# A change to a kernel

A Trainium2 kernel in Tile. Each change is traced through the code before it is run; then its result is given, and at the end why.

## The inputs

From the reference program:

~~~python
D_MODEL = 1024
BATCH = 1
SEQ = 512
DEPTH = 1
DEC_BATCH = 8
DEC_SEQ = 1
PAST_LEN = 256
PAGE_SIZE = 128
HEAD_DIM = 64
DN_HEADS = 8
NSA_HEADS = 8
NSA_KV_HEADS = 2
NSA_GROUP = NSA_HEADS // NSA_KV_HEADS
DN_WIDTH = DN_HEADS * HEAD_DIM
NSA_WIDTH = NSA_HEADS * HEAD_DIM
MIX_WIDTH = DN_WIDTH + NSA_WIDTH
CONV_WIDTH = 4
DN_CONV_DIM = 3 * DN_WIDTH
DN_CHUNK = 64
CMP_BLOCK = 64
SEL_BLOCK = 64
TOP_N = 16
N_LOCAL_BLOCKS = 2
WINDOW = 512
CMP_HIDDEN = 128
Q_BLOCK = 128
NSA_KV_KINDS = 6
MEM_LEN = 256
MEM_HEADS = 4
MEM_HEAD_DIM = D_MODEL // MEM_HEADS
D_FF = 4 * D_MODEL
RMS_EPS = 1e-6
FORCE_SCORE = 1e3
NEG_INF = -1e30
ATTN_SCALE = HEAD_DIM ** -0.5
OFF_DN_QKV = 0
OFF_DN_Z = OFF_DN_QKV + DN_CONV_DIM
OFF_DN_B = OFF_DN_Z + DN_WIDTH
OFF_DN_A = OFF_DN_B + DN_HEADS
OFF_NSA_Q = OFF_DN_A + DN_HEADS
OFF_NSA_KV = OFF_NSA_Q + NSA_WIDTH
OFF_NSA_G = OFF_NSA_KV + NSA_KV_KINDS * NSA_KV_HEADS * HEAD_DIM
IN_COLS = OFF_NSA_G + 3 * NSA_HEADS
~~~

The reference program's inputs, by name, type and shape:

~~~text
x_prompt: float32 [1, 512, 1024]
x_sample: float32 [8, 1, 1024]
mem_prompt: float32 [1, 256, 1024]
cache_nsa_kv: float32 [1, 20, 128, 4, 2, 64]
cache_win_kv: float32 [1, 8, 256, 2, 2, 64]
cache_mem_kv: float32 [1, 8, 256, 2, 4, 256]
state_dn_conv: float32 [1, 8, 3, 1536]
state_dn_rec: float32 [1, 8, 8, 64, 64]
page_table: int32 [8, 2]
ln_mix: float32 [1, 1024]
w_in: float32 [1, 1024, 3368]
dn_conv_w: float32 [1, 4, 1536]
dn_a_log: float32 [1, 8]
dn_dt_bias: float32 [1, 8]
dn_norm: float32 [1, 64]
cmp_pe: float32 [1, 2, 64, 64]
cmp_w1: float32 [1, 2, 4096, 128]
cmp_b1: float32 [1, 2, 128]
cmp_w2: float32 [1, 2, 128, 64]
w_out: float32 [1, 1024, 1024]
ln_mem: float32 [1, 1024]
ln_memkv: float32 [1, 1024]
w_mem_q: float32 [1, 1024, 1024]
w_mem_kv: float32 [1, 1024, 2048]
w_mem_o: float32 [1, 1024, 1024]
ln_ffn: float32 [1, 1024]
w_up: float32 [1, 1024, 4096]
w_down: float32 [1, 4096, 1024]
ln_final: float32 [1024]
~~~

## The kernel

This version passes the check below. Parts that the changes do not touch are left out, as marked.

~~~python
from contextlib import ExitStack
import numpy as np
import concourse.bass as bass
from concourse import mybir
F32 = mybir.dt.float32
F32R = mybir.dt.float32r
BF16 = mybir.dt.bfloat16
I32 = mybir.dt.int32
AF = mybir.ActivationFunctionType
ALU = mybir.AluOpType
AX = mybir.AxisListType
TILE = dict(schedule_with_timeline_sim=True)
# ... lines 13 to 21 left out
def constants():
    c = np.zeros((128, C_COLS), np.float32)
    p = np.arange(128)[:, None]
    f = np.arange(128)[None, :]
# ... lines 26 to 29 left out
    c[:, C_CAU:C_CAU + 128] = np.where(f <= p, 0.0, NEG)
    c[:, C_I64:C_I64 + 64] = p % 64 == f[:, :64]
    q = p + 128 * np.arange(4)[None, :]
    ok = (64 * (np.arange(8) + 1) - 1)[None, None, :] <= q[:, :, None]
    c[:, C_CMPM:C_CMPM + 32] = ok.reshape(128, 32)
    c[:, C_CMPA:C_CMPA + 32] = np.where(ok, 0.0, NEG).reshape(128, 32)
    c[:64, C_HB:C_HB + 8] = p[:64] // 8 == np.arange(8)[None, :]
    c[:64, C_XB:C_XB + 8] = np.where(p[:64] // 8 == np.arange(8)[None, :], 0.0, NEG)
    c[:64, C_XC:C_XC + 32] = np.where(p[:64] // 8 == np.arange(32)[None, :] // 4, 0.0, NEG)
    c[:, C_PP] = np.arange(128)
# ... lines 40 to 47 left out
def win_columns():
    q0, k0, v0, z0, kv0 = 0, 512, 1024, 1536, 2576
    tiles = []
    for nm, base in (("k", k0), ("q", q0), ("v", v0)):
        tiles += [(f"{nm}{j}", dims(base + 128 * j)) for j in range(4)]
    tiles += [("ck", dims(kv0)), ("cv", dims(kv0 + 128)), ("sk", dims(kv0 + 256)), ("wk", dims(kv0 + 512)), ("sv", dims(kv0 + 384)), ("wv", dims(kv0 + 640))]
    for r in range(4):
        tiles.append((f"nq{r}", dims(2064 + 64 * r, 64) + dims(2064 + 64 * (r + 4), 64)))
    tiles += [(f"z{j}", dims(z0 + 128 * j)) for j in range(4)]
    return tiles
# ... lines 58 to 64 left out
def layout(i):
    a = {k: np.asarray(v) for k, v in i.items()}
    def fm(x):
        return x.T.reshape(8, 128, -1).transpose(1, 0, 2)
    def panels(w):
        k, n = w.shape
        return w.reshape(k // 1024, 8, 128, n // 128, 128).transpose(0, 3, 2, 1, 4)
    o = {"consts": constants()}
    xp, xs = a["x_prompt"][0], a["x_sample"][:, 0]
    o["xa"] = fm(xp[:256])
    o["xb"] = fm(np.concatenate([xp[256:], xs], 0))
    o["xm"] = fm(a["mem_prompt"][0])
    w = a["w_in"][0]
    o["w_in"] = np.stack([panels(w[:, c])[0, 0] for _, c in win_columns()])
    o["w_bag"] = w[:, bag_columns()].reshape(8, 128, 40).transpose(1, 0, 2)
    wo = a["w_out"][0]
    rows = list(range(512))
    for h in nsa_heads():
        rows += dims(512 + 64 * h, 64)
    o["w_out"] = panels(wo[rows])[0]
    o["w_mq"] = panels(a["w_mem_q"][0])[0]
    o["w_mo"] = panels(a["w_mem_o"][0])[0]
    o["w_mk"] = panels(a["w_mem_kv"][0][:, :1024])[0]
    o["w_mv"] = a["w_mem_kv"][0][:, 1024:].reshape(4, 2, 128, 2, 512).transpose(3, 0, 2, 1, 4)
    o["w_up"] = panels(a["w_up"][0])[0]
    o["w_dn"] = panels(a["w_down"][0])
# ... lines 91 to 94 left out
    al = np.tile(a["dn_a_log"][0][None, :], (128, 4))
    dt = np.tile(a["dn_dt_bias"][0][None, :], (128, 4))
    o["small"] = np.concatenate(
        g + [a["cmp_b1"][0].T, np.concatenate([dnn, dnn])[:, None], cw, cs, al, dt], 1)
# ... lines 99 to 102 left out
    npg = pages.shape[0]
# ... lines 104 to 106 left out
    o["pages"] = np.concatenate([cmp_, skt, sv], 1)
    o["page_table"] = np.tile(a["page_table"].reshape(1, 16), (128, 1))
    win = a["cache_win_kv"][0]
    o["wkt"] = win[:, :, 0].transpose(2, 3, 0, 1).reshape(128, 8, 256)
    o["wv"] = win[:, :, 1].reshape(8, 2, 128, 128).transpose(2, 0, 1, 3)
# ... lines 112 to 116 left out
    return {k: np.ascontiguousarray(v) for k, v in o.items()}
# ... lines 118 to 122 left out
def unlayout(r):
    y = np.concatenate([r["ya"], r["yb"]], 2).transpose(2, 1, 0).reshape(520, 1024)
    kv = r["kvp"].reshape(6, 2, 64, 520).transpose(3, 0, 1, 2)
    win_s = np.concatenate([r["win_s"].reshape(8, 255, 2, 2, 64), kv[512:, 4:][:, None]], 1)[None]
# ... lines 127 to 131 left out
    out = (
        y[:512].reshape(1, 512, 1024), y[512:].reshape(8, 1, 1024),
        kv[:512, :4].reshape(1, 1, 512, 4, 2, 64), kv[:512, 4:].reshape(1, 1, 512, 2, 2, 64),
        np.concatenate([mk, mv], 1).reshape(1, 1, 256, 2, 4, 256),
        cv[:3].reshape(1, 1, 3, 1536), rp,
        kv[512:, :4].reshape(1, 8, 1, 4, 2, 64), win_s,
        np.concatenate([cs, cv[3:].reshape(8, 1, 1536)], 1).reshape(1, 8, 3, 1536),
        r["rec_s"].transpose(2, 1, 0, 3).reshape(1, 8, 8, 64, 64),
    )
    return tuple(np.ascontiguousarray(x) for x in out)
class Build:
    def __init__(self, tc, I, O, dbg=None):
        self.tc, self.nc, self.I, self.O, self.dbg = tc, tc.nc, I, O, dbg
# ... lines 145 to 148 left out
    def mm(self, out, lhsT, rhs, start=True, stop=True):
        self.nc.tensor.matmul(out, lhsT, rhs, start=start, stop=stop, skip_group_check=True)
    def copy(self, out, in_):
        self.flip ^= 1
        if self.flip:
            self.nc.scalar.copy(out, in_)
        else:
            self.nc.vector.tensor_copy(out, in_)
    def transpose(self, out, in_):
        k = in_.shape[0]
        self.nc.tensor.transpose(out, in_, self.ident[:k, :k])
    def psum(self, tag):
        t = self.ps.tile([128, 512], F32, tag=tag, name=f"ps_{tag}", bufs=1 if tag in "om" else 2)
        return t
    def split(self, hi, lo, x):
        self.nc.scalar.copy(hi, x)
        self.nc.vector.tensor_tensor(lo, x, hi.bitcast(F32), op=ALU.subtract)
    def panel(self, src):
# ... lines 167 to 174 stand in the diff
    def mm3(self, out, ahi, alo, bhi, blo, start, stop):
        self.mm(out, ahi, bhi, start=start, stop=False)
        self.mm(out, ahi, blo, start=False, stop=False)
        self.mm(out, alo, bhi, start=False, stop=stop)
    def gemm(self, w, x, n, k0=8):
        hi, lo = w
        ps = self.psum("g")
        m = hi.shape[2]
# ... lines 183 to 189 stand in the diff
        ws = [(j, self.panel(panels[j])) for j in js]
        for h in range(2):
            for j, w in ws:
                done(j, h, self.gemm(w, xs[h], HN[h]))
    def ssq(self, acc, c, x, n, eng=None):
        nc = self.nc
        eng = eng or nc.gpsimd
        if c == 0:
            nc.scalar.activation(acc[:, :n], x, AF.Square)
# ... lines 199 to 201 left out
        eng.tensor_tensor(acc[:, :n], acc[:, :n], sq[:, :n], op=ALU.add)
    def rstd(self, acc, n, tag="t"):
        nc = self.nc
        ps = self.psum(tag)
        self.mm(ps[:, :n], self.ones[:], acc[:, :n])
# ... lines 207 to 210 left out
    def normed(self, x, n, r, gain, hi, lo):
        nc = self.nc
        for c in range(8):
            y = self.tp.tile([128, 264], F32, tag="xn", name="xn", bufs=3)
# ... lines 215 to 217 left out
            self.split(hi[:, c, :], lo[:, c, :], y[:, :n])
# ... lines 219 to 222 left out
    def run(self):
        tc, nc, I = self.tc, self.nc, self.I
        with ExitStack() as es:
            pool = lambda **k: es.enter_context(tc.tile_pool(**k))
            self.cp = pool(name="cp", bufs=1)
            self.xp = pool(name="xp", bufs=1)
            self.xnp = pool(name="xnp", bufs=1)
            self.wp = pool(name="wp", bufs=3)
            self.tp = pool(name="tp", bufs=2)
            self.ps = pool(name="ps", bufs=2, space=bass.MemoryType.PSUM)
            self.dp = pool(name="dp", bufs=1, space=bass.MemoryType.DRAM)
            self.setup()
            self.mixers()
            self.rest()
    def setup(self):
        nc, I, cp = self.nc, self.I, self.cp
# ... lines 239 to 241 left out
        for c in range(0, 8, 2):
            nc.sync.dma_start(self.xh[0][:, c:c + 2, :], I["xa"][:, c:c + 2, :])
        small = self.small = cp.tile([128, S_COLS], F32, name="small")
        nc.sync.dma_start(small[:], I["small"])
        for c in range(0, 8, 4):
            nc.sync.dma_start(self.xh[1][:, c:c + 4, :], I["xb"][:, c:c + 4, :])
        cst = self.cst = cp.tile([128, C_COLS], F32, name="cst")
        nc.sync.dma_start(cst[:], I["consts"])
# ... lines 250 to 259 left out
        self.xn = []
        for h in range(2):
            n = HN[h]
            acc = self.tp.tile([128, 264], F32, tag="ssq", name="ssq")
            for c in range(8):
                self.ssq(acc, c, self.xh[h][:, c, :], n, nc.vector)
            r = self.rstd(acc, n)
            hl = self.xhl(h)
            self.normed(self.xh[h], n, r, 0, *hl)
            self.xn.append(hl)
    def mixers(self):
        tc, nc, I, O = self.tc, self.nc, self.I, self.O
        with ExitStack() as es:
# ... lines 273 to 276 left out
            tiles = win_columns()
            names = [n for n, _ in tiles]
            panels = [I["w_in"][j] for j in range(len(tiles))]
            self.alloc_dn()
            self.zs = self.mp.tile([128, 4, 8], F32, name="zs")
            self.nq = self.mp.tile([128, 4, 520], F32, name="nq")
            self.nk = {b: self.mp.tile([128, 520], F32, name=f"nk{b}") for b in ("s", "w")}
            self.nv = {b: self.mp.tile([128, 4, 128], F32, name=f"nv{b}") for b in ("s", "w")}
            self.vnew = {b: self.mp.tile([8, 128], F32, name=f"vn{b}") for b in ("s", "w")}
            def done(j, h, ps):
                n = names[j]
                if n == "bag":
                    self.bag(h, ps)
                elif n in ("ck", "cv"):
                    self.cmp_tile("ck cv".split().index(n), h, ps)
                elif n[0] in "kqv" and n[1].isdigit():
                    self.dn_tile(n[0], int(n[1]), h, ps)
                elif n[0] == "z":
                    self.z_tile(int(n[1]), h, ps)
                elif n[:2] == "nq":
                    r = int(n[2])
                    t0 = 256 * h
                    nc.scalar.activation(self.nq[:, r, t0:t0 + HN[h]], ps, AF.Copy, scale=0.125)
                else:
# ... lines 301 to 309 stand in the diff
            self.cmp_hidden(0)
            self.cmp_blocks(1)
            run("q0", "q1")
            run("q2", "q3")
# ... lines 314 to 316 left out
            run("v0", "v1")
            run("v2", "v3")
            run("sk", "wk")
            run("sv", "wv")
            self.dn_samples()
            run("nq0", "nq1")
# ... lines 323 to 336 stand in the diff
        pg = mp.tile([128, 16], I32, name="pg")
        nc.sync.dma_start(pg[:], I["page_table"])
        self.idx = mp.tile([128, 16], I32, name="idx")
        nc.vector.tensor_scalar(self.idx[:], pg[:], 128.0, self.cst[:, C_PP:C_PP + 1], op0=ALU.mult, op1=ALU.add)
        self.w2 = mp.tile([128, 2, 64], F32, name="w2")
        nc.sync.dma_start(self.w2[:], I["w2"])
    def gather(self, out, k, off):
        self.nc.gpsimd.indirect_dma_start(
            out=out, out_offset=None, in_=self.I["pages"],
            in_offset=bass.IndirectOffsetOnAxis(ap=self.idx[:, k:k + 1], axis=0), element_offset=off)
    def cmp_tile(self, kind, h, ps):
        t0 = 256 * h
        if h == 0:
            self.kvt = getattr(self, "kvt", {})
            self.kvt[kind] = self.ap.tile([128, 520], F32, tag="kv", name="kv")
        self.copy(self.kvt[kind][:, t0:t0 + HN[h]], ps)
# ... lines 353 to 356 left out
    def cmp_blocks(self, kind):
        nc = self.nc
        kv = self.kvt[kind]
        G = self.G = self.xp.tile([128, 81, 32], F32, tag="x", name="G")
        src = kv[:, 0:512].rearrange("p (b k r) -> p b k r", b=8, r=2)
        for g in range(2):
            for par in range(2):
                self.copy(G[64 * par:64 * par + 64, 8 * g:8 * g + 8, :], src[64 * g:64 * g + 64, :, :, par])
        nc.gpsimd.dma_start(G[:, 16, :], self.I["pe"][kind])
        for k in range(16):
            self.gather(G[:, 17 + 4 * k:21 + 4 * k, :].rearrange("p a b -> p (a b)"), k, 128 * kind)
    def cmp_hidden(self, kind):
        nc, mp, ap, G = self.nc, self.mp, self.ap, self.G
        ps1 = self.psum("m")
        for q in range(4):
            w = self.wp.tile([128, 8, 128], F32, tag="raw", name="w1", bufs=2)
            nc.sync.dma_start(w[:], self.I["w1"][kind, q])
# ... lines 374 to 382 left out
        if kind == 0:
# ... lines 384 to 388 left out
            for g in range(2):
                p = slice(64 * g, 64 * g + 64)
# ... lines 391 to 405 left out
    def kv_tile(self, n, h, ps):
        nc, ap = self.nc, self.ap
        t0 = 256 * h
        br = n[0]
        kind = {"sk": 2, "sv": 3, "wk": 4, "wv": 5}[n]
        if n[1] == "k":
            dst = self.nk[br]
        else:
            if h == 0:
                self.kvt[kind] = ap.tile([128, 520], F32, tag="kv", name="kv")
            dst = self.kvt[kind]
        self.copy(dst[:, t0:t0 + HN[h]], ps)
# ... lines 418 to 420 left out
        if n[1] == "v":
# ... lines 422 to 424 left out
            self.copy(self.nv[br][:].rearrange("p c f -> p (c f)"), pt[:])
            pt = self.psum("t")
            self.transpose(pt[0:8, 0:128], dst[:, 512:520])
            self.copy(self.vnew[br][:], pt[0:8, 0:128])
# ... lines 429 to 434 left out
    def decay(self, out, x, dt, al, shape):
        nc = self.nc
        y = self.mp.tile(shape, F32, name=f"dy{shape[0]}")
        l = self.mp.tile(shape, F32, name=f"dl{shape[0]}")
# ... lines 439 to 441 left out
        nc.scalar.activation(l[:], l[:], AF.Ln, bias=self.eps[:shape[0], 1:2])
# ... lines 443 to 445 left out
    def bag(self, h, ps):
        nc, mp, sm = self.nc, self.mp, self.small
        if h == 0:
            self.bt = self.ap.tile([128, 520], F32, tag="pre", name="bt", bufs=3)[0:40]
        bt = self.bt
        self.copy(bt[:, 256 * h:256 * h + HN[h]], ps)
# ... lines 452 to 477 left out
        self.be = mp.tile([128, 2, 32], F32, name="be")
# ... lines 479 to 488 left out
    def alloc_dn(self):
        mp = self.mp
        self.qk = [mp.tile([128, 2, 2, 512], F32, tag=f"qk{i}", name=f"qk{i}") for i in range(2)]
        self.vt = mp.tile([128, 4, 512], F32, name="vt")
        self.kt = mp.tile([128, 4, 512], F32, name="kt")
        self.P = mp.tile([128, 4, 8, 128], F32, name="P")
# ... lines 495 to 500 left out
    def dn_tile(self, kind, j, h, ps):
        nc, ap, sm = self.nc, self.ap, self.small
        ct = {"q": 0, "k": 4, "v": 8}[kind] + j
        if h == 0:
            self.pre = getattr(self, "pre", {})
            pre = self.pre[ct] = ap.tile([128, 515], F32, tag="pre", name="pre", bufs=3)
            nc.gpsimd.memset(pre[:, 0:3], 0.0)
            nc.scalar.copy(pre[:, 3:259], ps)
            return
        pre = self.pre.pop(ct)
        nc.scalar.copy(pre[:, 259:515], ps[:, 0:256])
        nc.scalar.copy(self.cv[:, ct, 3:11], ps[:, 256:264])
        nc.gpsimd.tensor_copy(self.cv[:, ct, 0:3], pre[:, 512:515])
        acc = ap.tile([128, 512], F32, tag="acc", name="acc")
        w = lambda i: sm[:, S_CW + 4 * ct + i:S_CW + 4 * ct + i + 1]
        nc.scalar.activation(acc[:], pre[:, 0:512], AF.Copy, scale=w(0))
        for i in range(1, 4):
            nc.vector.scalar_tensor_tensor(acc[:], pre[:, i:i + 512], w(i), acc[:], op0=ALU.mult, op1=ALU.add)
        s = ap.tile([128, 512], F32, tag="sgm", name="sgm")
        nc.vector.tensor_scalar(s[:], acc[:], -43.0, None, op0=ALU.max)
        self.silu_gate(s[:], None)
        nc.gpsimd.tensor_tensor(acc[:], acc[:], s[:], op=ALU.mult)
        if kind == "v":
            src = acc[:]
        else:
            nc.scalar.activation(s[:], acc[:], AF.Square)
# ... lines 527 to 530 left out
            src = []
            for i in range(2):
                dst = self.qk[i][:, :, "qk".index(kind), 128 * j:128 * j + 128]
                src += [dst[:, 0], dst[:, 1]]
                c2 = lambda x: x[:, 256 * i:256 * i + 256].rearrange("p (c t) -> p c t", c=2)
                nc.vector.scalar_tensor_tensor(dst, c2(acc), 0.125 if kind == "q" else 1.0, c2(s), op0=ALU.mult, op1=ALU.mult)
# ... lines 537 to 539 left out
        for c in range(4):
            self.transpose(pt[:, 128 * c:128 * c + 128], src[c] if kind == "k" else src[:, 128 * c:128 * c + 128])
        pt = pt[:].rearrange("p (c f) -> p c f", c=4)
        if kind == "v":
            self.copy(self.vt[:, :, 128 * j:128 * j + 128], pt)
        else:
            sc = self.ex[:, 1, :, 2 * j:2 * j + 2].unsqueeze(3).to_broadcast([128, 4, 2, 64])
            nc.vector.tensor_tensor(self.kt[:, :, 128 * j:128 * j + 128].rearrange("p c (e d) -> p c e d", e=2),
                                    pt.rearrange("p c (e d) -> p c e d", e=2), sc, op=ALU.mult)
    def dn_decay(self):
        nc, ap, tri = self.nc, self.ap, self.cst[:, C_TRI:C_TRI + 128]
        t4 = tri.unsqueeze(1).to_broadcast([128, 4, 128])
        for c in range(4):
            for g in range(2):
                G = ap.tile([128, 4, 128], F32, tag="DT", name="GT")
# ... lines 555 to 557 left out
                dt = self.P[:, c, 4 * g:4 * g + 4, :]
                nc.scalar.activation(dt.rearrange("p h i -> p (h i)"), E[:], AF.Exp)
                nc.gpsimd.tensor_tensor(dt, dt, t4, op=ALU.mult)
    def dn_mats(self):
        nc, ap, P = self.nc, self.ap, self.P
        self.aqd = self.dp.tile([4, 128, 8, 128], F32, name="aqd")
        for c in range(4):
            AQ = ap.tile([128, 8, 128], F32, tag=("nb", "Xs")[c % 2], name="AQ", bufs=1)
            qT, kT = (self.qk[c // 2][:, c % 2, i, :] for i in range(2))
            for g in range(2):
                for e in range(2):
                    r = slice(64 * e, 64 * e + 64)
                    pk = self.psum("s")
                    for a in range(2):
                        t = slice(128 * (2 * g + a), 128 * (2 * g + a) + 128)
                        self.mm(pk[:, 128 * a:128 * a + 128], kT[r, t], kT[r, t])
                        self.mm(pk[:, 256 + 128 * a:384 + 128 * a], kT[r, t], qT[r, t])
                    hs = slice(4 * g + e, 4 * g + 4, 2)
                    nc.vector.tensor_tensor(AQ[:, hs, :], pk[:, 256:512].rearrange("p (a i) -> p a i", a=2), P[:, c, hs, :], op=ALU.mult)
                    for a in range(2):
                        h = 4 * g + 2 * a + e
                        nc.vector.scalar_tensor_tensor(P[:, c, h, :], pk[:, 128 * a:128 * a + 128], self.sg[:, c, h:h + 1],
                                                       P[:, c, h, :], op0=ALU.mult, op1=ALU.mult)
            nc.gpsimd.dma_start(self.aqd[c], AQ[:])
    def dn_solve(self):
        nc, ap = self.nc, self.ap
        P = self.P[:].rearrange("p c h i -> p (c h) i")
        nb = ap.tile([128, 32, 32], F32, tag="nb", name="nb", bufs=1)
        X = ap.tile([128, 32, 32], F32, tag="Xs", name="Xs", bufs=1)
        blk = [slice(32 * b, 32 * b + 32) for b in range(4)]
        for s in blk:
            nc.vector.transpose(nb[s], P[s, :, s].rearrange("p c i -> p i c"))
# ... lines 590 to 592 left out
        for j in range(31):
# ... lines 594 to 596 left out
            nc.gpsimd.tensor_tensor(tv, nb[:, j + 1:32, j].unsqueeze(2).to_broadcast([128, n, m]),
                                    X[:, j, 0:m].unsqueeze(1).to_broadcast([128, n, m]), op=ALU.mult)
            nc.gpsimd.tensor_tensor(X[:, j + 1:32, 0:m], X[:, j + 1:32, 0:m], tv, op=ALU.subtract)
        for s in blk:
            nc.vector.transpose(P[s, :, s].rearrange("p c i -> p i c"), X[s])
        self.X = X
    def dn_double(self):
        nc, ap, X = self.nc, self.ap, self.X
        P = self.P[:].rearrange("p c h i -> p (c h) i")
        blk = [slice(32 * b, 32 * b + 32) for b in range(4)]
        XB = ap.tile([128, 32, 32], F32, tag="nb", name="XB", bufs=1)
        for s in blk[:3]:
            nc.vector.transpose(XB[s].rearrange("p c j -> p j c"), X[s].rearrange("p i j -> p j i"))
        Y = ap.tile([64, 32, 32], F32, tag="Xs", name="Y", bufs=1)
        nc.scalar.copy(Y[0:32], XB[0:32])
        for k0 in (0, 16):
            for lo in (0, 64):
                pt, pu = self.psum("s"), self.psum("t")
                p, u = (t[:].rearrange("p (c i) -> p c i", c=16) for t in (pt, pu))
                ts = ap.tile([128, 16, 32], F32, tag="acc", name="ts")
                a, b = slice(lo, lo + 32), slice(lo + 32, lo + 64)
                for k in range(16):
                    self.mm(p[b, k, :], P[a, k0 + k, b], XB[a, k0 + k, :])
                self.copy(ts[b], p[b])
                for k in range(16):
                    self.mm(u[a, k, :], ts[b, k, :], P[b, k0 + k, b])
                    if lo == 0:
                        self.mm(u[b, k, :], P[b, k0 + k, b], ts[b, k, :])
                nc.vector.tensor_scalar(P[a, k0:k0 + 16, b], u[a], -1.0, None, op0=ALU.mult)
                if lo == 0:
                    nc.vector.tensor_scalar(Y[b, k0:k0 + 16, :], u[b], -1.0, None, op0=ALU.mult)
        for k1 in (0, 8, 16, 24):
            pt, pu = self.psum("s"), self.psum("t")
            p, u = (t[:].rearrange("p (c i) -> p c i", c=8) for t in (pt, pu))
            ts = ap.tile([128, 8, 64], F32, tag="acc", name="ts2")
            for k in range(8):
                self.mm(p[64:128, k, 0:32], P[0:64, k1 + k, 64:128], Y[0:64, k1 + k, :])
            for k in range(8):
                self.mm(p[64:128, k, 32:64], P[32:64, k1 + k, 64:128], XB[32:64, k1 + k, :])
            self.copy(ts[64:128], p[64:128])
            for k in range(8):
                self.mm(u[0:64, k, :], ts[64:128, k, :], P[64:128, k1 + k, 64:128])
            nc.vector.tensor_scalar(P[0:64, k1:k1 + 8, 64:128], u[0:64], -1.0, None, op0=ALU.mult)
    def head_norm(self, o, P, H, out):
        nc, ap = self.nc, self.ap
        q = ap.tile([128, 512], F32, tag="sgm", name="hq")
        qv = q[:P, 0:64 * H].rearrange("p (h d) -> p h d", h=H)
        m = ap.tile([128, 8], F32, tag="hm", name="hm", bufs=2)
        nc.gpsimd.tensor_tensor(qv, o, o, op=ALU.mult)
        nc.vector.tensor_reduce(m[:P, 0:H], qv, axis=AX.X, op=ALU.add)
        nc.scalar.activation(m[:P, 0:H], m[:P, 0:H], AF.Ln, bias=self.eps[:P, 0:1], scale=1.0 / 64)
        nc.scalar.activation(m[:P, 0:H], m[:P, 0:H], AF.Exp, scale=-0.5)
        nc.vector.tensor_tensor(out, o, m[:P, 0:H].unsqueeze(2).to_broadcast([P, H, 64]), op=ALU.mult)
    def dn_chain(self):
        nc, ap, mp = self.nc, self.ap, self.mp
# ... lines 652 to 656 left out
        def state(c):
            rr = self.vt[:, c, :]
            if c:
                qT, kT = (self.qk[c // 2][:, c % 2, i, :] for i in range(2))
                pk, pq = self.psum("s"), self.psum("t")
                for ps, x in ((pk, kT), (pq, qT)):
                    for p in range(4):
                        self.mm(ps[:, 128 * p:128 * p + 128], x[:, 128 * p:128 * p + 128], S[:, p, :])
                r = ap.tile([128, 512], F32, tag="pre", name="cr", bufs=3)
# ... lines 666 to 671 stand in the diff
                    nc.gpsimd.tensor_tensor(sv, sv, self.ex[r0, 2, c, e:8:2].unsqueeze(2).to_broadcast([64, 4, 64]), op=ALU.mult)
            pv = self.psum("s")
            for h in range(8):
# ... lines 675 to 680 stand in the diff
                self.mm(pu[p0:p0 + 64, 64 * (h // 2):64 * (h // 2) + 64], self.kt[:, c, 64 * h:64 * h + 64], v[:, 64 * h:64 * h + 64])
            for e in range(2):
                r0 = slice(64 * e, 64 * e + 64)
                sv = S[r0, :, 64 * e:64 * e + 64]
                uv = pu[r0, 0:256].rearrange("p (a d) -> p a d", a=4)
                if c:
                    nc.vector.tensor_tensor(sv, sv, uv, op=ALU.add)
                else:
                    nc.vector.tensor_copy(sv, uv)
            if c:
                q = qe[c] = ap.tile([128, 512], F32, tag="pre", name="cq", bufs=3)
                nc.vector.tensor_tensor(h8(q[:]), h8(pq[:]), bc(self.ex[:, 0, c, :]), op=ALU.mult)
        def output(c):
            AQ = ap.tile([128, 8, 128], F32, tag=("nb", "Xs")[c % 2], name="cAQ", bufs=1)
            nc.sync.dma_start(AQ[:], self.aqd[c])
            po = self.psum("o")
            for h in range(8):
                self.mm(po[:, 64 * h:64 * h + 64], AQ[:, h, :], vn[c][:, 64 * h:64 * h + 64])
            o = ap.tile([128, 512], F32, tag="sgm", name="co")
            if c:
                nc.vector.tensor_tensor(o[:], po[:], qe[c][:], op=ALU.add)
            else:
                nc.scalar.copy(o[:], po[:])
            self.head_norm(h8(o[:]), 128, 8, h8(o[:]))
            pt = self.psum("t")
# ... lines 706 to 739 stand in the diff
        w = sm[:, S_CW:S_CW + 48].rearrange("p (c j) -> p c j", j=4)
        nc.sync.dma_start(self.O["cs_o"], st[:, :, 1:3, :])
        nc.gpsimd.dma_start(self.O["cv_o"], self.cv[:])
        a = mp.tile([128, 12, 8], F32, name="sa")
# ... lines 744 to 771 left out
    def dn_state(self):
        nc, ap, mp = self.nc, self.ap, self.mp
        q, k, v, kb, dec = self.sample
        nc.sync.dma_start(self.vt[:], self.I["rec"].rearrange("p c b v -> p c (b v)"))
        po = mp.tile([128, 32], F32, name="so")
        i64 = self.cst[:, C_I64:C_I64 + 64].unsqueeze(1).to_broadcast([128, 8, 64])
        for c in range(4):
            R = self.vt[:, c, :].rearrange("p (b v) -> p b v", b=8)
            b8 = slice(8 * c, 8 * c + 8)
            bc = lambda x: x[:, b8].unsqueeze(2).to_broadcast([128, 8, 64])
            t1 = ap.tile([128, 8, 64], F32, tag="DT", name="st1")
            t2 = ap.tile([128, 8, 64], F32, tag="DT", name="st2")
            nc.gpsimd.tensor_tensor(t1[:], R, bc(kb), op=ALU.mult)
            nc.vector.tensor_tensor(t2[:], i64, bc(v), op=ALU.mult)
            nc.vector.tensor_tensor(t1[:], t1[:], t2[:], op=ALU.add)
# ... lines 787 to 789 left out
            nc.vector.tensor_tensor(t2[:], ps[:].rearrange("p (b v) -> p b v", b=8), bc(k), op=ALU.mult)
            nc.vector.tensor_tensor(R, R, t2[:], op=ALU.add)
            ps = self.psum("m")
            for b in range(8):
                for e in range(2):
                    r = slice(64 * e, 64 * e + 64)
                    self.mm(ps[r, b:b + 1], R[r, b, :], q[r, 8 * c + b:8 * c + b + 1])
            nc.vector.tensor_copy(po[:, b8], ps[:, 0:8])
        nc.gpsimd.dma_start(self.O["rec_s"].rearrange("p c b v -> p c (b v)"), self.vt[:])
        t = mp.tile([128, 32], F32, name="sot")
        nc.vector.tensor_tensor(t[:], po[:], po[:], op=ALU.mult)
        ps = self.psum("m")
# ... lines 802 to 804 left out
        nc.vector.tensor_tensor(po[:], po[:], t[:], op=ALU.mult)
        self.osm = mp.tile([128, 4, 8], F32, name="osm")
        nc.vector.scalar_tensor_tensor(self.osm[:].rearrange("p c b -> p (c b)"), po[:], self.small[:, S_DNN:S_DNN + 1],
                                       self.zs[:].rearrange("p c b -> p (c b)"), op0=ALU.mult, op1=ALU.mult)
    def nsa_cmp_prompt(self):
        nc, ap, mp = self.nc, self.ap, self.mp
        ps = self.psum("m")
        for qi in range(4):
            for r in range(4):
                self.mm(ps[:, 64 * qi + 16 * r:64 * qi + 16 * r + 16], self.nq[:, r, 128 * qi:128 * qi + 128], self.kcz[:])
# ... lines 815 to 822 left out
        nc.vector.tensor_tensor(sv, sv, mb, op=ALU.subtract)
# ... lines 824 to 828 left out
        nc.vector.tensor_tensor(m[:], m[:], self.sg[:, :, 16:40:3], op=ALU.mult)
        nc.vector.tensor_tensor(sv, sv, mb, op=ALU.mult)
        pt = self.psum("m")
        for qi in range(4):
# ... lines 833 to 839 stand in the diff
        kp = {}
        kpt = self.xp.tile([128, 2, 2, 2, 512], F32R, tag="x", name="kp")
        for x, br in enumerate("sw"):
            for g in range(2):
                t = kp[br, g] = kpt[:, x, g]
                src = self.nk[br][64 * g:64 * g + 64, 0:512]
                for rows in (lo_, up_):
                    nc.scalar.copy(t[rows, 0, :], src)
                for rows in (lo_, up_):
                    nc.vector.tensor_tensor(t[rows, 1, :], src, t[64 * g:64 * g + 64, 0, :].bitcast(F32), op=ALU.subtract)
        for r in range(4):
            qp = []
            for g in range(2):
                t = ap.tile([128, 512], F32R, tag=("pre", "acc")[g], name=f"qp{g}", bufs=3 - g)
                rows, oth = (lo_, up_) if g == 0 else (up_, lo_)
                src = self.nq[rows, r, 0:512]
                nc.scalar.copy(t[rows], src)
                nc.vector.tensor_tensor(t[oth], src, t[rows].bitcast(F32), op=ALU.subtract)
                qp.append(t)
            po = self.psum("o")
            for g in range(2):
                self.mm(po[64 * g:64 * g + 64, :], self.vcz[:, 2 * r + g, :], self.pc[:], True, False)
            for x, br in enumerate("sw"):
# ... lines 863 to 873 stand in the diff
                        self.mm(s[:, n - 128:n], self.idb[:], self.caub[:], False, True)
                        m = ap.tile([128, 2], F32, tag="am", name="am", bufs=4)
                        nc.vector.tensor_reduce(m[:, 0:1], s[:, 0:n], axis=AX.X, op=ALU.max, negate=True)
                        nc.scalar.activation(p[:, 0:n], s[:, 0:n], AF.Exp, bias=m[:, 0:1], accum_out=m[:, 1:2])
                        nc.vector.reciprocal(m[:, 1:2], m[:, 1:2])
                        gate = self.sg[:, qi, 16 + 3 * h + 1 + x:16 + 3 * h + 2 + x]
                        nc.vector.tensor_scalar(p[:, 0:n], p[:, 0:n], m[:, 1:2], gate, op0=ALU.mult, op1=ALU.mult)
                        pt = self.psum("t")
                        for j in range(qi + 1):
                            self.transpose(pt[:, 128 * j:128 * j + 128], p[:, 128 * j:128 * j + 128])
                        nc.scalar.copy(t[:, 0:n], pt[:, 0:n])
# ... lines 885 to 895 stand in the diff
            k = self.vt[:].rearrange("p c (b t) -> p c b t", b=2)
            v = [ap.tile([128, 4, 2, 128], F32, tag=("nb", "Xs")[i], name=f"vv{br}", bufs=1) for i in range(2)]
            if br == "w":
                nc.gpsimd.dma_start(k, self.I["wkt"].rearrange("p (c b) t -> p c b t", b=2))
                for i in range(2):
                    nc.gpsimd.dma_start(v[i][:], self.I["wv"][:, 4 * i:4 * i + 4])
            else:
                for b in range(8):
                    for p in range(2):
                        self.gather(k[:, b // 2, b % 2, 128 * p:128 * p + 128], 2 * b + p, 256)
                for b in range(8):
                    for p in range(2):
                        self.gather(v[b // 4][:, b % 4, p, :], 2 * b + p, 384)
            return k, v
        nc.sync.dma_start(self.O["win_s"], self.I["win"][:, 1:256, :])
# ... lines 911 to 915 left out
        for g in range(2):
            rows = slice(64 * g, 64 * g + 64)
            src = self.nq[rows, :, 512:520].rearrange("p r b -> p b r")
            nc.vector.tensor_copy(qa[rows, :, g:8:2], src)
            for b in range(8):
                nc.vector.tensor_copy(qz[rows, b, 8 * b + g:8 * b + 8:2], self.nq[rows, :, 512 + b])
# ... lines 922 to 933 left out
        po = self.psum("m")
        s = self.psum("s")
        self.mm(s[0:64, 0:32], qaf, self.kcs[:])
        e = ap.tile([64, 32], F32, tag="nc", name="ncm", bufs=1)
        nc.vector.tensor_tensor(e[:], s[0:64, 0:32], self.cst[0:64, C_XC:C_XC + 32], op=ALU.add)
        softmax(e[:], 0)
        pt = self.psum("t")
        self.transpose(pt[0:32, 0:64], e[:])
        nc.vector.tensor_copy(cm[:], pt[0:32, 0:64])
        self.mm(po[:, 0:64], self.vcs[:], cm[:], True, False)
        loaded = load("s")
        yield
        for x, br in enumerate("sw"):
            kt, vv = loaded
            s = self.psum("s")
            for b in range(8):
                self.mm(s[0:64, 0:256], qz[:, b, :], kt[:, b // 2, b % 2, :], b == 0, b == 7)
            self.mm(s[0:64, 256:264], qaf, self.nk[br][:, 512:520])
            e = ap.tile([64, 264], F32, tag="sgm", name="ns")
            nc.scalar.copy(e[:, 0:256], s[0:64, 0:256])
# ... lines 954 to 959 left out
            nc.vector.tensor_copy(big[:].rearrange("p a c -> p (a c)"), pt[:, 0:128])
            nc.vector.tensor_copy(new[:], pt[0:8, 128:192])
            self.mm(po[:, 0:64], self.vnew[br][:], new[:], False, False)
            for b in range(8):
                for p in range(2):
                    self.mm(po[:, 8 * b:8 * b + 8], vv[b // 4][:, b % 4, p, :], big[:, p, 8 * b:8 * b + 8], False, x + p == 2)
# ... lines 966 to 976 stand in the diff
        self.ssq(acc, c, xh[:, c, :], HN[h])
    def rest(self):
        tc, nc, I, O = self.tc, self.nc, self.I, self.O
        X = self.xp.tile([128, 8, 520], F32, tag="x", name="x2")
        self.xh = [X[:, :, 0:256], X[:, :, 256:520]]
        nc.sync.dma_start(self.xh[0], I["xa"])
        nc.sync.dma_start(self.xh[1], I["xb"])
        with ExitStack() as es:
# ... lines 985 to 987 left out
            accs = [self.tp.tile([128, 264], F32, tag="ssq", name="ssq") for _ in range(2)]
            self.gemm_pairs([I["w_out"][j] for j in range(8)], self.xs,
                            lambda j, h, ps: self.residual(self.xh[h], accs[h], j, h, ps))
            xs = self.next_norm(accs, 2)
# ... lines 992 to 995 left out
            self.gemm_pairs([I["w_mq"][j] for j in range(8)], xs, put)
            xs = [self.xhl(h) for h in range(2)]
            self.mem_samples(xs)
            accs = [self.tp.tile([128, 264], F32, tag="ssq", name="ssq") for _ in range(2)]
            self.gemm_pairs([I["w_mo"][j] for j in range(8)], xs,
                            lambda j, h, ps: self.residual(self.xh[h], accs[h], j, h, ps))
            xs = self.next_norm(accs, 3)
        with ExitStack() as es:
            pool = lambda **k: es.enter_context(tc.tile_pool(**k))
            self.ap = pool(name="ap3", bufs=2, reuse_waits="tile")
            for q in range(4):
                hs = [(self.ap.tile([128, 8, HN[h]], F32R, tag=f"hh{h}", name=f"hh{h}"),
                       self.ap.tile([128, 8, HN[h]], F32R, tag=f"hl{h}", name=f"hl{h}")) for h in range(2)]
                def up(j, h, ps):
# ... lines 1010 to 1014 left out
                    self.split(hs[h][0][:, j, :], hs[h][1][:, j, :], s[:, :n])
                self.gemm_pairs([I["w_up"][8 * q + j] for j in range(8)], xs, up)
                if q < 3:
                    dn = lambda j, h, ps: nc.vector.tensor_tensor(self.xh[h][:, j, :], self.xh[h][:, j, :], ps, op=ALU.add)
                else:
                    accs = [self.tp.tile([128, 264], F32, tag="ssq", name="ssq") for _ in range(2)]
                    dn = lambda j, h, ps: self.residual(self.xh[h], accs[h], j, h, ps)
                self.gemm_pairs([I["w_dn"][q, j] for j in range(8)], hs, dn)
            for h in range(2):
                n = HN[h]
                r = self.rstd(accs[h], n)
                for c in range(8):
                    y = self.tp.tile([128, 264], F32, tag="xn", name="y", bufs=3)
# ... lines 1028 to 1030 left out
    def next_norm(self, accs, gain):
        out = []
        for h in range(2):
# ... lines 1034 to 1036 left out
            out.append(hl)
        return out
    def mem_kv(self):
        nc, ap, mp, I = self.nc, self.ap, self.mp, self.I
        xm = [self.wp.tile([128, 4, 256], F32, tag="raw", name="xm", bufs=2) for i in range(2)]
        acc = self.tp.tile([128, 264], F32, tag="ssq", name="ssqm")
        for i in range(2):
            nc.sync.dma_start(xm[i][:], I["xm"][:, 4 * i:4 * i + 4])
        for c in range(8):
            self.ssq(acc, c, xm[c // 4][:, c % 4, :], 256)
        r = self.rstd(acc, 256, "g")
        hi, lo = (mp.tile([128, 8, 256], F32R, tag=f"qk{i}", name=f"xm{i}") for i in range(2))
        self.normed(xm, 256, r, 1, hi, lo)
        self.mkd = self.dp.tile([128, 8, 256], F32, name="mkd")
        self.mvd = self.dp.tile([256, 1024], F32, name="mvd")
        for j in range(8):
            ps = self.gemm(self.panel(I["w_mk"][j]), (hi, lo), 256)
            t = ap.tile([128, 256], F32, tag="kv", name="mkt")
            self.copy(t[:], ps)
            nc.gpsimd.dma_start(self.mkd[:, j, :], t[:])
        for p in range(2):
            pv = [self.psum("g"), self.psum("g")]
            for k4 in range(4):
                whi, wlo = self.panel(I["w_mv"][p, k4])
                for m in range(2):
                    ms = slice(128 * m, 128 * m + 128)
                    for k in range(2):
                        kk = 2 * k4 + k
                        self.mm3(pv[m][:], hi[:, kk, ms], lo[:, kk, ms], whi[:, k, :], wlo[:, k, :], kk == 0, kk == 7)
            for m in range(2):
                fs = slice(512 * p, 512 * p + 512)
                t = ap.tile([128, 512], F32, tag="kv", name="mvt")
                self.copy(t[:], pv[m][:])
# ... lines 1070 to 1072 left out
    def mem_load(self):
        self.mK = []
        for b in range(8):
            t = self.ap.tile([128, 8, 256], F32, tag="mK", name="mK", bufs=4)
            self.nc.sync.dma_start(t[:], self.I["mkt"][b])
            self.mK.append(t)
    def mem_head(self, xs, h):
# ... lines 1080 to 1086 left out
        self.split(k[0][:], k[1][:], kr[:])
        self.split(v[0][:], v[1][:], vr[:])
        for h2 in range(2):
            q = [ap.tile([128, 2, 256], F32R, tag=f"mq{i}", name=f"mq{i}") for i in range(2)]
            self.split(q[0][:], q[1][:], self.qm[:, 2 * h:2 * h + 2, 256 * h2:256 * h2 + 256])
            pT = [ap.tile([128, 2, 256], F32R, tag=f"mp{i}", name=f"mp{i}") for i in range(2)]
            pt = self.psum("t")
            for i in range(2):
                qs = slice(128 * i, 128 * i + 128)
# ... lines 1096 to 1098 left out
                m = ap.tile([128, 2], F32, tag="mm", name="mmx", bufs=4)
# ... lines 1100 to 1106 left out
            self.split(pT[0][:].rearrange("p a b -> p (a b)"), pT[1][:].rearrange("p a b -> p (a b)"), pt[:])
            for d in range(2):
                fs = slice(128 * d, 128 * d + 128)
                po = self.psum("om"[d])
                for mt in range(2):
                    self.mm3(po[:, 0:256], v[0][:, mt, fs], v[1][:, mt, fs], pT[0][:, mt, :], pT[1][:, mt, :], mt == 0, mt == 1)
                self.split(xs[h2][0][:, 2 * h + d, 0:256], xs[h2][1][:, 2 * h + d, 0:256], po[:, 0:256])
    def mem_samples(self, xs):
        nc, ap, mp = self.nc, self.ap, self.mp
# ... lines 1116 to 1122 left out
        self.mem_head(xs, 0)
# ... lines 1124 to 1129 left out
        for b in range(8):
            t = ap.tile([128, 2, 1024], F32, tag="mK", name="mV", bufs=4)
            nc.sync.dma_start(t[:], self.I["mv"][b])
            V.append(t)
# ... lines 1134 to 1146 left out
        for b4 in range(2):
            self.mem_head(xs, 1 + b4)
            po = [self.psum("g"), self.psum("g")]
            for b in range(4):
                for mt in range(2):
                    for f in range(2):
                        self.mm(po[f][32 * b:32 * b + 32, :], pz[:, mt, 4 * b4 + b, :], V[4 * b4 + b][:, mt, 512 * f:512 * f + 512], mt == 0, mt == 1)
# ... lines 1154 to 1164 left out
def kernel(**inputs):
# ... lines 1166 to 1170 left out
    I = {n: nc.dram_tensor(f"in_{n}", a.shape, mybir.dt.from_np(a.dtype), kind="ExternalInput").ap() for n, a in arrays.items()}
    O = {n: nc.dram_tensor(f"out_{n}", s, F32, kind="ExternalOutput").ap() for n, s in OUTS.items()}
# ... lines 1173 to 1176 left out
~~~

## The check

Each version is built for the chip and then run in the instruction-level simulator with its race detector on. The run must end, and the outputs must be finite and agree with the reference within bounds. A version can fail by a data race, a semaphore race, a deadlock, NaN or inf, wrong values, a read of memory that it has not written, or a refusal by the build. The simulator fills memory that was never written with NaN and refuses most reads of bytes that still belong to an earlier tile. Tile gives a tile its slot at its first write; tiles of one tag take their slots in the order in which the code first writes them, while other ready work may be reordered; a deadlock over slots is found when the kernel is built.

## Change 1, to the kernel above

~~~diff
--- before.py
+++ after.py
@@ -167,8 +167,8 @@
         n = src.shape[-1]
         shape = [128, 8, n] if n <= 128 else [128, 2, n]
         raw = self.wp.tile(shape, F32, tag="raw", name="wraw", bufs=2)
-        hi = self.wp.tile(shape, F32R, tag="whi", name="whi")
-        lo = self.wp.tile(shape, F32R, tag="wlo", name="wlo")
+        hi = self.wp.tile(shape, F32R, tag="whi", name="whi", bufs=2)
+        lo = self.wp.tile(shape, F32R, tag="wlo", name="wlo", bufs=2)
         self.nc.sync.dma_start(raw[:], src)
         self.split(hi[:], lo[:], raw[:])
         return hi, lo
@@ -183,7 +183,7 @@
         for k in range(8):
             self.mm3(ps[:m, :n], hi[:, k, :], lo[:, k, :], x[0][:, k, :], x[1][:, k, :], k == 0, k == 7)
         return ps[:m, :n]
-    def gemm_pairs(self, panels, xs, done, group=2):
+    def gemm_pairs(self, panels, xs, done, group=1):
         for i in range(0, len(panels), group):
             self.gemm_group(panels, range(i, min(i + group, len(panels))), xs, done)
     def gemm_group(self, panels, js, xs, done):
@@ -301,9 +301,10 @@
                     self.kv_tile(n, h, ps)
             names.append("bag")
             panels.append(I["w_bag"])
-            def run(*tiles):
-                self.gemm_group(panels, [names.index(t) for t in tiles], self.xn, done)
-            run("bag", "k0", "k1")
+            def run(*tiles, group=1):
+                self.gemm_pairs([panels[names.index(t)] for t in tiles], self.xn, lambda j, h, ps: done(names.index(tiles[j]), h, ps), group)
+            run("bag", "k0", group=2)
+            run("k1")
             self.dn_decay()
             run("ck", "cv")
             run("k2", "k3")
@@ -323,14 +324,21 @@
             run("nq2", "nq3")
             self.dn_double()
             self.nsa_cmp_prompt()
-            self.dn_chain()
-            run("z0", "z1")
-            run("z2", "z3")
+            chain, nsa = self.dn_chain(), self.nsa_prompt()
+            for i, _ in enumerate(chain):
+                next(nsa)
+                if i in (4, 8):
+                    run(*(("z0", "z1") if i == 4 else ("z2", "z3")))
+            self.dn_gate()
             self.dn_state()
+            samples = self.nsa_samples()
+            for i, _ in enumerate(nsa):
+                if i % 8 == 7:
+                    next(samples, None)
+            for _ in samples:
+                pass
             self.xs = [self.xhl(h) for h in range(2)]
-            samples = self.nsa_samples()
-            self.nsa_prompt(lambda r: r and next(samples))
-            self.dn_out()
+            self.mixed()
             self.mem_kv()
     def load_pages(self):
         nc, I, mp = self.nc, self.I, self.mp
@@ -666,6 +674,7 @@
                 nc.vector.tensor_tensor(h8(r[:]), h8(pk[:]), bc(self.ex[:, 0, c, :]), op=ALU.mult)
                 nc.vector.tensor_tensor(r[:], rr, r[:], op=ALU.subtract)
                 rr = r[:]
+                yield
                 for e in range(2):
                     r0 = slice(64 * e, 64 * e + 64)
                     sv = S[r0, :, 64 * e:64 * e + 64]
@@ -675,6 +684,7 @@
                 self.mm(pv[:, 64 * h:64 * h + 64], self.P[:, c, h, :], rr[:, 64 * h:64 * h + 64])
             v = vn[c] = ap.tile([128, 512], F32, tag="acc", name="cvn")
             nc.vector.tensor_tensor(h8(v[:]), h8(pv[:]), bc(self.sg[:, c, 0:8]), op=ALU.mult)
+            yield
             pu = self.psum("m")
             for h in range(8):
                 p0 = 64 * (h % 2)
@@ -706,34 +716,41 @@
             for p in range(4):
                 self.transpose(pt[:, 128 * p:128 * p + 128], o[:, 128 * p:128 * p + 128])
             nc.scalar.activation(self.kt[:, c, :], pt[:], AF.Copy, scale=self.small[:, S_DNN:S_DNN + 1])
-        state(0)
+        yield from state(0)
         for c in range(1, 4):
-            state(c)
+            yield from state(c)
             output(c - 1)
+            yield
         output(3)
         for e in range(2):
             r0 = slice(64 * e, 64 * e + 64)
             nc.gpsimd.dma_start(self.O["rec_p"][r0], S[r0, :, 64 * e:64 * e + 64])
-    def dn_out(self):
-        for c in range(4):
-            hi, lo = self.xs[c // 2]
-            t = slice(128 * (c % 2), 128 * (c % 2) + 128)
-            if c == 3:
+    def mixed(self):
+        for h in range(2):
+            hi, lo = self.xs[h]
+            for j in range(4):
+                self.split(hi[:, 4 + j, 0:256], lo[:, 4 + j, 0:256], self.nq[:, j, 256 * h:256 * h + 256])
+            for c in (2 * h, 2 * h + 1):
+                t = slice(128 * (c % 2), 128 * (c % 2) + 128)
+                self.split(hi[:, 0:4, t], lo[:, 0:4, t], self.kt[:, c, :].rearrange("p (a t) -> p a t", a=4))
+            if h:
                 self.split(hi[:, 0:4, 256:264], lo[:, 0:4, 256:264], self.osm[:])
-            self.split(hi[:, 0:4, t], lo[:, 0:4, t], self.kt[:, c, :].rearrange("p (a t) -> p a t", a=4))
+                self.split(hi[:, 4:8, 256:264], lo[:, 4:8, 256:264], self.nqs[:])
     def z_tile(self, j, h, ps):
         nc = self.nc
         n = HN[h]
         if h == 0:
-            self.zt = self.ap.tile([128, 520], F32, tag=("kv", "DT")[j // 2], name="zt")
-        s = self.zt[:, 256 * h:256 * h + n]
+            self.pre["z", j] = self.ap.tile([128, 520], F32, tag=("kv", "DT")[j // 2], name="zt")
+        s = self.pre["z", j][:, 256 * h:256 * h + n]
         nc.vector.tensor_scalar(s, ps, -43.0, None, op0=ALU.max)
         self.silu_gate(s, None)
         nc.vector.tensor_tensor(s, ps, s, op=ALU.mult)
-        o = self.kt[:, 2 * h:2 * h + 2, 128 * j:128 * j + 128]
-        nc.gpsimd.tensor_tensor(o, o, s[:, 0:256].rearrange("p (c t) -> p c t", c=2), op=ALU.mult)
         if h:
             nc.vector.tensor_copy(self.zs[:, j, :], s[:, 256:264])
+    def dn_gate(self):
+        for j in range(4):
+            o = self.kt[:, :, 128 * j:128 * j + 128]
+            self.nc.gpsimd.tensor_tensor(o, o, self.pre.pop(("z", j))[:, 0:512].rearrange("p (c t) -> p c t", c=4), op=ALU.mult)
     def dn_samples(self):
         nc, ap, mp, sm = self.nc, self.ap, self.mp, self.small
         st = sm[:, S_CS:S_CS + 288].rearrange("p (c j b) -> p c j b", j=3, b=8)
@@ -833,7 +850,7 @@
             self.transpose(pt[0:64, 128 * qi:128 * qi + 128], s[:, qi].rearrange("p h n -> p (h n)"))
         self.pc = mp.tile([64, 512], F32, name="pc")
         self.copy(self.pc[:], pt[0:64, :])
-    def nsa_prompt(self, then):
+    def nsa_prompt(self):
         nc, ap, mp = self.nc, self.ap, self.mp
         lo_ = slice(0, 64)
         up_ = slice(64, 128)
@@ -863,11 +880,12 @@
                 for qi in range(4):
                     q = slice(128 * qi, 128 * qi + 128)
                     n = 128 * (qi + 1)
-                    i = (qi + x) % 2
-                    p2, t2 = (self.P[:, 2 * i + k].rearrange("p (g a) t -> p g (a t)", g=2) for k in range(2))
+                    ts = []
                     for g in range(2):
                         h = 2 * r + g
-                        p, t = p2[:, g, :], t2[:, g, :]
+                        p = ap.tile([128, 512], F32, tag="np", name="np")
+                        t = ap.tile([128, 512], F32, tag="nt", name="nt")
+                        ts.append(t)
                         s = self.psum("s")
                         self.mm(s[:, 0:n], qp[g][:, q], kp[br, g][:, 0, 0:n], True, False)
                         self.mm(s[:, 0:n], qp[g][:, q], kp[br, g][:, 1, 0:n], False, False)
@@ -885,11 +903,10 @@
                     for j in range(qi + 1):
                         for g in range(2):
                             rows = slice(64 * g, 64 * g + 64)
-                            self.mm(po[rows, q], self.nv[br][:, j, rows], t2[:, g, 128 * j:128 * j + 128], False, x == 1 and j == qi)
-            for h in range(2):
-                hi, lo = self.xs[h]
-                self.split(hi[:, 4 + r, 0:256], lo[:, 4 + r, 0:256], po[:, 256 * h:256 * h + 256])
-            then(r)
+                            self.mm(po[rows, q], self.nv[br][:, j, rows], ts[g][:, 128 * j:128 * j + 128], False, x == 1 and j == qi)
+                    yield
+            nc.scalar.copy(self.nq[:, r, 0:512], po[:])
+            yield
     def nsa_samples(self):
         nc, ap, mp = self.nc, self.ap, self.mp
         def load(br):
@@ -966,11 +983,10 @@
             if x == 0:
                 loaded = load("w")
                 yield
-        pv = po[:, 0:64].rearrange("p (b r g) -> p r g b", b=8, r=4)
-        hi, lo = self.xs[1]
+        self.nqs = mp.tile([128, 4, 8], F32, name="nqs")
         for g in range(2):
             rows = slice(64 * g, 64 * g + 64)
-            self.split(hi[rows, 4:8, 256:264], lo[rows, 4:8, 256:264], pv[rows, :, g, :])
+            nc.vector.tensor_copy(self.nqs[rows], po[rows, 0:64].rearrange("p (b r g) -> p r g b", b=8, r=4)[:, :, g, :])
         yield
     def residual(self, xh, acc, c, h, ps):
         self.nc.vector.tensor_tensor(xh[:, c, :], xh[:, c, :], ps, op=ALU.add)
~~~

### Trace

1. The diff, hunk by hunk:
 - `panel`: tags `whi` and `wlo` go from 3 buffers to 2.
 - `gemm_pairs`: default group 2 becomes 1.
 - `run`: goes through `gemm_pairs`. `"bag", "k0"` form a pair and `k1` runs alone.
 - Main sequence: `dn_chain` and `nsa_prompt` are interleaved as generators. z tiles run at i = 4 and 8, then `dn_gate`, `dn_state`, the rest of nsa with samples, and `mixed`.
 - `state`: two yields are added, before the S update and after `vn[c]`. The chain driver yields after each `output(c - 1)`.
 - `mixed` replaces `dn_out`. It splits `nq`, `kt`, `osm` and `nqs` into `self.xs`.
 - `z_tile`: four z tiles stay live under `self.pre["z", j]`, tags `kv` and `DT`. `dn_gate` multiplies them into `kt`.
 - `nsa_prompt`: p and t move from `self.P` to tags `np` and `nt`. It yields per (x, qi), copies `po` into `nq`, then yields again.
 - `nsa_samples`: the result goes to a new tile `nqs`.

2. Weights. Would two `whi`/`wlo` slots block a group? `gemm_group` makes all panels of a group first. The largest group is `run("bag", "k0", group=2)`, with two panels. All others have one. In `mem_kv`, each panel is used before the next is made. Two slots hold the largest group, so this closes.

3. Names in `run`. The lambda receives j as an index into the selected list and maps it with `names.index(tiles[j])`. For `run("z2", "z3")`, j = 1 gives `z3`, which reaches `z_tile(3, ...)`. This is correct.

4. Space. A [128,8,128] fp32 panel is 4096 bytes per partition, so one buffer less of `whi` and of `wlo` frees 8192. `np` and `nt` at [128,512] fp32 are 2048 each. With the pool's default, which stands in an omitted line but is taken as 2, they add 8192. `nqs` adds 128 bytes before padding. The growth is small and the full total cannot be formed.

5. Yield counts. State(0) skips the `if c:` yield, so it yields once, i = 0. State(1) yields at i = 1, 2. Then its remainder and `output(0)` run, followed by the yield i = 3. State(2) gives 4, 5 and `output(1)` gives 6. State(3) gives 7, 8 and `output(2)` gives 9. `output(3)` ends the chain. That is ten `next(nsa)` calls. The nsa generator yields 9 times per r (2 branches × 4 qi, plus one), 36 in all, so no StopIteration occurs. The remaining 26 yields advance samples at 7, 15 and 23, and the closing loop drains the rest.

6. Data moves. Does nsa still overwrite `self.P` while the chain reads it? No: `p = ap.tile([128, 512], F32, tag="np", name="np")` is separate. Does `nc.scalar.copy(self.nq[:, r, 0:512], po[:])` destroy a later operand? The q operands for r were read at the start of that r, and the samples read columns 512 to 519. `mixed` reads 0 to 511 after all four copies. `self.nqs` is written for both g before `mixed`. `dn_gate` comes after `output(3)` has written the last chunk of `kt`, and every z tile by then is written. These close.

7. Slots in PSUM. `psum` has `bufs=1 if tag in "om" else 2`. Tag `o` therefore has one slot. It is asked for by nsa once per r, `po = self.psum("o")`, and by `output(c)`, also `po = self.psum("o")`. Code order with the interleaving:
 - i = 0: nsa step 1 makes qp0, qp1 and po(r=0). The first write to po is `self.mm(po[64 * g:64 * g + 64, :], self.vcz[...], self.pc[:], True, False)`. Then x = 0, qi = 0 runs.
 - i = 1: nsa x = 0, qi = 1.
 - i = 2: nsa x = 0, qi = 2.
 - Then the rest of state(1) and `output(0)`, which first-writes its own `po`.
 - i = 3: nsa x = 0, qi = 3. Then x = 1, qi = 0 to 3 at i = 4 to 7. The copy out of po(r=0) follows at i = 8.
 Five (x, qi) steps of nsa still accumulate into po(r=0) when `output(0)` wants the only `o` slot.

8. Can reordering save it, by running nsa r = 0 to its end before `output(0)`'s matmuls? The remaining nsa steps write new tiles of tag `t`: `pt = self.psum("t")`, then transposes of p. `output(0)` also has `pt = self.psum("t")`, and its first write is `self.transpose(pt[:, 128 * p:...], o[...])`. In code order this precedes the `t` tiles of nsa step i = 3. Tiles of one tag are first written in code order, so nsa step 3's pt cannot be first-written before output(0)'s pt.

9. Following the cycle: output(0)'s `pt` needs `o`, which passes through `head_norm` and is read from output(0)'s `po`. That `po` needs the slot of nsa's po(r=0). The slot is released only after `nc.scalar.copy(self.nq[:, r, 0:512], po[:])`, which needs the last accumulation, x = 1, qi = 3. That needs nsa's later `t` tiles, which stand behind output(0)'s `pt`. The cycle closes, and a free second `t` slot does not help because the order itself holds it.

10. Tag `acc`, a second place. `vn[0]` takes one slot before i = 0. qp1 takes the other with `tag=("pre", "acc")[g]` and `bufs=3 - g`, which is 2 for g = 1. At state(1), `v = vn[c] = ap.tile(..., tag="acc")` needs a third. `vn[0]` is last read in `output(0)`, blocked in step 9, and qp1 is last read at nsa x = 1, qi = 3. So `vn[1]` joins the same wait.

11. Was this absent before? Formerly `self.dn_chain()` ran to its end before `nsa_prompt`, so neither `o` nor `acc` was held across the other's use.

12. Weighing: the data moves and shapes of steps 2, 3 and 6 hold. The single `o` slot held across `output(0)` is certain on every schedule that keeps first-write order per tag, and `acc` tightens it. The cycle lies in slot allocation, so the build would be expected to find it before any value is computed. The forecast is a deadlock.

Verdict before the run: it deadlocks (chance of passing: 5 in 100).

### Result

The version deadlocked.

~~~text
DeadlockException: Deadlock detected!
Tile x2_5450 (needed by I-5451, InstDMACopy from kernel.py::998) is waiting for a slot of tag 'x' of pool 'xp' (bufs=1); all of that tag's slots are held by kp_2841.
Tile cAQ_3673 (needed by I-3674, InstDMACopy from kernel.py::705) is waiting for a slot of tag 'Xs' of pool 'ap' (bufs=1); all of that tag's slots are held by cAQ_3326.
Tile cAQ_3608 (needed by I-3609, InstDMACopy from kernel.py::705) is waiting for a slot of tag 'nb' of pool 'ap' (bufs=1); all of that tag's slots are held by cAQ_3019.
Tile ps_o_3021 (needed by I-3022, InstMatmult from kernel.py::150) is waiting for a slot of tag 'o' of pool 'ps' (bufs=1); all of that tag's slots are held by ps_o_2864.
Tile cvn_2966 (needed by I-2967, InstTensorTensor from kernel.py::686) is waiting for a slot of tag 'acc' of pool 'ap' (bufs=2); all of that tag's slots are held by cvn_2839, qp1_2861.
Tile wraw_5014 (needed by I-5017, InstDMACopy from kernel.py::172) is waiting for a slot of tag 'raw' of pool 'wp' (bufs=2); all of that tag's slots are held by xm_4946, xm_4947.
Tile xm1_4979 (needed by I-4983, InstTensorTensor from kernel.py::165) is waiting for a slot of tag 'qk1' of pool 'mp' (bufs=1); all of that tag's slots are held by qk1_233.
Tile xn_4992 (needed by I-4993, InstTensorScalarPtr from kernel.py::216) is waiting for a slot of tag 'xn' (without tag= or offset=, a tile's tag is its name) of pool 'tp' (bufs=3); all of that tag's slots are held by xn_4980, xn_4984, xn_4988.
If the tiles on a line above must be live at the same time, raise bufs= for their tag or give some of them another tag.
  line 1189, in kernel: with tile.TileContext(nc, **TILE) as tc:
~~~

## Trying a fix

Steps 9 and 10 found it. `ps_o_3021` is the `po` of `output(0)`, waiting on `ps_o_2864`, nsa's `po`; `cvn_2966` is `vn[1]`, waiting on `cvn_2839` and `qp1_2861`. A repair must separate the accumulators and keep the chain to one live `vn`.

~~~diff
--- before.py
+++ after.py
@@ -704,5 +704,5 @@
             AQ = ap.tile([128, 8, 128], F32, tag=("nb", "Xs")[c % 2], name="cAQ", bufs=1)
             nc.sync.dma_start(AQ[:], self.aqd[c])
-            po = self.psum("o")
+            po = self.psum("m")
             for h in range(8):
                 self.mm(po[:, 64 * h:64 * h + 64], AQ[:, h, :], vn[c][:, 64 * h:64 * h + 64])
@@ -717,10 +717,9 @@
                 self.transpose(pt[:, 128 * p:128 * p + 128], o[:, 128 * p:128 * p + 128])
             nc.scalar.activation(self.kt[:, c, :], pt[:], AF.Copy, scale=self.small[:, S_DNN:S_DNN + 1])
-        yield from state(0)
-        for c in range(1, 4):
+        for c in range(4):
             yield from state(c)
-            output(c - 1)
-            yield
-        output(3)
+            output(c)
+            if c < 3:
+                yield
         for e in range(2):
             r0 = slice(64 * e, 64 * e + 64)
~~~

`output(c)` takes tag `m` after `pu` is read, and `vn[c]` dies before `vn[c + 1]`, so `acc` holds one `vn` and one `qp1`. Tag `pre` needs at most three slots, and `pq` leaves nsa one `t` slot. The chain still yields ten times, and no buffer is added. Tiles in left-out lines remain unverified and are the main risk. Chance of passing: 80 in 100.

The patched version passed the check.

The pass confirms that with both hunks no slot cycle remains and the space suffices; neither was tried alone, nor run on a chip. The patch cures the fault for the check. It gives up letting `state(c)` precede `output(c - 1)`, but keeps the interleaving with nsa. "keep the chain to one live `vn`" is not something a repair must supply: moving `qp1` off `acc` would also let two `vn` tiles fit.

## Why change 1 failed

Tiles of one tag are first written in code order, the rule given with the check. A tile held across a `yield` can therefore block the other generator's request for its tag, and reordering cannot carry the release ahead of that request when the release needs tiles of a shared tag whose first writes stand behind that of a tile that itself waits on the request. Before the change, `self.dn_chain()` ended before `nsa_prompt` began, so neither phase held a slot across the other's requests.

On a chip. The build stops while the instructions are being ordered, so no program exists and nothing reaches a chip.

The trace in hindsight. Steps 7 to 9 decided it, and step 10 found the second wait. The message confirms the `o` holder and both `acc` holders. It prints no `t` line, so the link through `t` in steps 8 and 9 rests on the first-write rule and the code. The counts of step 5 still hold in the patched version, with ten chain yields, although their places moved. Step 4 left the space total open; the patched version adds no buffer and passed, so `np`, `nt` and `nqs` fit.

To carry over. When two phases that ran one after the other are interleaved as generators, list each tile that one holds across a yield, such as a PSUM accumulator or an operand tile. For each, check whether the other phase asks for that tag before the release when no slot of it is left, and whether the steps up to the release use tags whose first-write order puts them behind that request or behind a tile that waits on it. Once it has been first-written, a tile held across a yield does no harm while a slot of its tag stays free for the other phase, as `pq` shows in the patched version with the two slots of `t`.
